# A change to a kernel

A Trainium2 kernel in raw Bass. Each change is traced through the code before it is run; then its result is given, and at the end why.

## The inputs

From the reference program:

~~~python
D_MODEL = 1024
BATCH = 1
SEQ = 256
DEPTH = 2
N_MIXERS = 2
SB_HEADS = 16
SB_HEAD_DIM = D_MODEL // SB_HEADS
SB_BLOCK = 128
RET_HEADS = 4
RET_QK_DIM = D_MODEL // RET_HEADS
RET_V_DIM = 2 * D_MODEL // RET_HEADS
RET_CHUNK = 128
ROPE_BASE = 10000.0
MLP_HIDDEN = 4 * D_MODEL
RMS_EPS = 1e-6
GN_EPS = 1e-6
N_SB_LAYERS = (DEPTH + N_MIXERS - 1) // N_MIXERS
N_RET_LAYERS = DEPTH // N_MIXERS
F32 = jnp.float32
DEPTH_2 = 1
N_META = 16
BLOCK = 128
PAD = BLOCK - N_META
EPS = 1e-6
NEG_INF = -1e30
H_A = 8
DK_A = 128
DV_A = 128
CONV_K = 4
CHUNK = 64
H_B = 8
DH_B = 128
FORGET_BIAS = 2.0
N_KEYS = 128
N_EXPERTS = N_KEYS * N_KEYS
H_P = 8
D_QP = 256
TOPK = 16
PEER_BLOCK = 256
A_QK = H_A * DK_A
A_V = H_A * DV_A
B_W = H_B * DH_B
BRANCH_W = A_V
CONV_CH = 2 * A_QK + A_V
IN_SIZES = (CONV_CH, A_V, H_A, H_A, 3 * B_W, H_B, 2 * D_MODEL)
IN_COLS = 2 * A_QK + 2 * A_V + 2 * H_A + 3 * B_W + H_B + 2 * D_MODEL
_drawn_inputs = setup_inputs
def setup_inputs(seed=0):
    out = dict(first_inputs(seed))
    for name, value in second_inputs(seed + 1).items():
        if name != "x":
            out[name + "_2"] = value
    return out
def setup_inputs(seed=0):
    import zlib
    import numpy as np
    out = dict(_drawn_inputs(seed))
    spreads = {}
    factors = {'norm_mix_2': 4.606,
     'o_norm_a_2': 8.0,
     'q_norm_b_2': 8.0,
     'k_norm_b_2': 8.0,
     'f_bias_2': 4.861,
     'norm_ffn_2': 8.0,
     'peer_wq_2': 4.04,
     'peer_sub_keys_2': 3.98,
     'expert_u_2': 4.446,
     'expert_v_2': 4.003}
    for name, (base, spread) in spreads.items():
        noise = np.random.default_rng([zlib.crc32(name.encode()), seed]).standard_normal(out[name].shape)
        drawn = base * np.exp(spread * noise) if base else spread * noise
        out[name] = jnp.asarray(drawn.astype(out[name].dtype))
    for name, factor in factors.items():
        out[name] = (out[name] * factor).astype(out[name].dtype)
    return out
~~~

## The kernel

This version passes the check below. Parts that the changes do not touch are left out, as marked.

~~~python
from contextlib import ExitStack
import numpy as np
import concourse.bass as bass
from concourse import mybir
F32 = mybir.dt.float32
F32R = mybir.dt.float32r
I32 = mybir.dt.int32
U32 = mybir.dt.uint32
ALU = mybir.AluOpType
ACT = mybir.ActivationFunctionType
AX = mybir.AxisListType.X
P = 128
D = 1024
KD = D // P
S = 256
NT = S // P
# ... lines 17 to 25 left out
KEYS, TOPK, PEER_H = 128, 16, 8
EPS = 1e-6
BANK = 512
BLK = 2048
SLOTS = 2
PARTS = 2
NUV = 16
# ... lines 33 to 40 stand in the diff
ROWS_K = BLK // BANK
LN_EXP = "natural_log_exp_and_others"
TILES = [(0, META), (META, P), (META + P, P)]
AT_ONCE = ("ident", "ones", "from_here", "g_mix0", "g_mix1", "g_mlp0", "g_mlp1", "g_mixer", "g_peer_cols")
FIRST_BLOCK = ("sb_keep", "sb_cap", "cos", "sin", "decay", "g_final")
PEER_ONLY = ("g_peer", "keys", "iota")
# ... lines 47 to 57 left out
def weight_stream(a):
    w_in = a["w_in_2"][0]
    at = np.cumsum([0, CONV_CH, D, H2, H2, CONV_CH, H2, 2 * D])
    sb, ret = a["w_sb_in"][0], a["w_ret_in"][0]
    parts = [
# ... lines 63 to 76 left out
    where, at = {}, 0
# ... lines 78 to 87 left out
    before = (p < f)
# ... lines 89 to 128 left out
        self.sem, self.start, self.total = nc.alloc_semaphore(name), {}, 0
# ... lines 130 to 132 left out
    def at(self, stage, k):
        return self.start[stage] + k
class Steps:
    def __init__(self, nc, name):
        self.sem, self.n = nc.alloc_semaphore(name), 0
    def of(self, ins):
        ins.then_inc(self.sem, 1)
# ... lines 140 to 143 left out
        self.name, self.first, self.n = name, first, n
COLS = (("mlp_up0", 16), ("ret_qk", 8), ("mlp_up1", 16), ("conv", 12), ("branch_b", 4), ("queries", 8))
STREAM = (("sb_v", 4), ("sb_qk", 8), ("sb_out", 4), ("mlp_up0", 16), ("mlp_down0", 16), ("ret_qk", 8), ("ret_vg", 16),
          ("ret_out", 8), ("mlp_up1", 16), ("mlp_down1", 16), ("conv", 12), ("fa_qkv", 12), ("delta_z", 4),
          ("gates", 8), ("branch_a", 4), ("branch_b", 4), ("mix_out", 4), ("queries", 8))
N_BLOCKS = sum(n for _, n in STREAM)
HALVES = {"sb_v": 2, "sb_out": 2, "mlp_down0": 2, "ret_out": 2, "mlp_down1": 2, "mix_out": 2}
# ... lines 151 to 153 left out
HALF_BLOCKS = [(name, s, sub) for name, n in (("fa_qkv", 12), ("delta_z", 4), ("gates", 8), ("branch_a", 4))
# ... lines 155 to 167 left out
ROW_BUFFER, ROW_TURN, ROW_PRIOR = [], [], []
# ... lines 169 to 181 left out
SCORE_BANK = (0, 1, 2, 3, 0, 2, 3, 2)
class Program:
    def __init__(self, nc, ins, out, where):
        self.nc, self.ins, self.out, self.where = nc, ins, out, where
# ... lines 186 to 188 left out
    def place(self, name, shape, dt=F32):
        n = 4 * int(np.prod(shape[1:]))
        t = self.nc.alloc_sbuf_tensor_at(name, shape, dt, offset=self.top)
        self.top += (n + 31) // 32 * 32
        self.most = max(self.most, self.top)
        return t
    def place_constants(self, group):
        t = self.place("sb_" + group, [P, self.ins["constants_" + group].shape[1]])
        for name, (rows, at, n) in self.where[group].items():
            self.C[name] = t[0:rows, at:at + n]
        return t
    def memory(self):
# ... lines 201 to 203 left out
        self.psum = nc.alloc_psum_tensor("banks", [P, 8 * BANK], F32)
        slots = self.top
        self.raw = [self.place(f"weights{s}", [P, BLK]) for s in range(SLOTS)]
        self.w_hi = [self.place(f"weights_hi{s}", [P, BLK], F32R) for s in range(SLOTS)]
        self.w_lo = [self.place(f"weights_lo{s}", [P, BLK], F32R) for s in range(SLOTS)]
# ... lines 209 to 214 left out
        self.rstd = self.place("rstd", [P, 4])
# ... lines 216 to 281 left out
        at = self.top
# ... lines 283 to 298 left out
        at = self.top
# ... lines 300 to 303 left out
        at = self.top
# ... lines 305 to 311 left out
        self.scores = self.place("key_scores", [P, NT, 2 * PEER_H * KEYS])
        self.queries = self.place("queries", [P, 2, 2, S])
        self.pick_from = self.place("pick_from", [P, 2 * KEYS])
        rest = self.top
        self.pick_rest = self.place("pick_rest", [P, 2 * KEYS])
        self.top = rest
        self.hot = self.place("hot", [P, 2, TOPK, TOPK])
        self.best = self.place("best", [P, 2, TOPK])
        self.best_at = self.place("best_at", [P, 2, TOPK], U32)
        self.best_atf = self.place("best_atf", [P, 2, TOPK])
        self.cand_at = self.place("cand_at", [P, TOPK], U32)
# ... lines 323 to 328 stand in the diff
        self.gate = self.place("gate", [P, UNITS, TOPK])
        self.act_in = self.place("act_in", [P, UNITS, TOPK])
        self.coef = self.place("coef", [P, UNITS, TOPK])
        self.diag = self.place("diag", [P, TOPK, P])
        self.uv = [self.place(f"uv_rows{j}", [P, 2 * D]) for j in range(EARLY)]
        self.top = slots
        slots_of = [self.place(f"uv_rows{EARLY + j}", [P, 2 * D]) for j in range(3 * SLOTS)]
        self.ahead = self.uv[EARLY - AHEAD:]
        self.uv = self.uv[:EARLY - AHEAD] + slots_of[:SLOTS] + self.ahead + [slots_of[j] for j in (2, 4, 3, 5)]
# ... lines 338 to 342 left out
    def signals(self):
# ... lines 344 to 346 left out
        self.now_landed = nc.alloc_semaphore("now_landed")
        self.always_landed = nc.alloc_semaphore("always_landed")
        self.first_landed = nc.alloc_semaphore("first_landed")
# ... lines 350 to 360 stand in the diff
        self.st, at = {}, 0
        for name, n in STREAM:
            self.st[name] = Dense(name, at, n)
            at += n
        self.freed_v, self.freed_a = s("cols_banks_freed_by_vector"), s("cols_banks_freed_by_scalar")
# ... lines 366 to 376 left out
        for name, halves in HALVES.items():
# ... lines 378 to 380 left out
        self.rooted = s("roots_made")
# ... lines 382 to 434 left out
                 "back": 3, "A": 3, "T0": 3, "B": 13, "M": 15, "M1": 15, "Z": 15, "T": 15, "ks": 2,
                 "rhs": 2, "pv": 3, "vn": 3, "sp": 2, "po": 2, "state": 2, "out": 2}
        self.d = {n: s("d_" + n) for n in names}
        for group in range(2):
            for n, k in names.items():
                self.d[n].plan(group, k)
        self.half_made, self.fill_moved = nc.alloc_semaphore("half_blocks_made"), nc.alloc_semaphore("half_blocks_moved")
        self.z_gated = nc.alloc_semaphore("z_gated")
        self.fa_turned, self.fa_gain = nc.alloc_semaphore("fa_v_turned"), nc.alloc_semaphore("fa_gain")
        self.fa_v_put = nc.alloc_semaphore("fa_v_put")
        self.branch_hi = nc.alloc_semaphore("branch_hi_made")
# ... lines 446 to 457 stand in the diff
        return self.psum[:, b * BANK:b * BANK + width]
    def banks(self, first, n, width=BANK):
        return self.psum[:, first * BANK:(first + n) * BANK].rearrange("p (b n) -> p b n", b=n)[:, :, 0:width]
    def sync_blocks(self):
        w, own = self.ins["weights"], N_BLOCKS - AHEAD
        for b in range(own):
            if b == own - 1:
                self.sp.wait_ge(self.rows_done.sem, self.rows_done.at("mix_out", 4))
                self.sync_ahead(own)
                self.sync_ahead(own + 1)
            if b >= SLOTS:
                self.sp.wait_ge(self.lo_made, PARTS * (b - SLOTS + 1))
            self.sp.dma_start(self.raw[b % SLOTS][:, :], w[b]).then_inc(self.block_full[b % SLOTS], 16)
        self.sync_ahead(own + 2)
        self.sync_ahead(own + 3)
    def sync_ahead(self, b):
        j = b - (N_BLOCKS - AHEAD)
        self.sp.dma_start(self.ahead[j][:, :], self.ins["weights"][b]).then_inc(self.ahead_full[j], 16)
    def landing(self, b):
        j = b - (N_BLOCKS - AHEAD)
        if j >= 0:
            return self.ahead[j], (self.ahead_full[j], 16)
        return self.raw[b % SLOTS], (self.block_full[b % SLOTS], 16 * (b // SLOTS + 1))
    def scalar_split(self, b):
        if b >= N_BLOCKS:
            return
        n = BLK // PARTS
        raw, landed = self.landing(b)
        self.act.wait_ge(*landed)
        if b >= SLOTS:
            self.act.wait_ge(self.blocks_read, b - SLOTS + 1)
# ... lines 489 to 513 stand in the diff
        self.pe.matmul(out, wh, xl, start=False, stop=False)
        return self.pe.matmul(out, wl, xh, start=False, stop=last)
    def cols_freed(self, name, s):
        if name in PUT and s % 2 == 0:
            return self.freed_v.sem, self.freed_v.at(name, s // 2 + 1)
        return self.freed_a.sem, self.freed_a.at(name, s // 2 + 1 if name in PUT else s + 1)
    def tensor_cols(self, name, x, width, turned=None, s0=0, s1=None):
        pe, st = self.pe, self.st[name]
        xh, xl = x
        for s in range(s0, s1 or st.n):
            b = st.first + s
            pe.wait_ge(self.lo_made, PARTS * (b + 1))
# ... lines 526 to 536 left out
            mm.then_inc(self.blocks_read, 1)
# ... lines 538 to 543 left out
    def tensor_rows(self, name, n_k, x, turned=None, ready=None, between=None):
        pe, st, halves = self.pe, self.st[name], HALVES[name]
        per_half = n_k // ROWS_K
        for u in range(halves):
            for kb in range(per_half):
                b = st.first + u * per_half + kb
                last = u == halves - 1 and kb == per_half - 1
# ... lines 551 to 558 left out
                pe.wait_ge(self.lo_made, PARTS * (b + 1))
# ... lines 560 to 571 left out
                mm.then_inc(self.blocks_read, 1)
        if turned:
            for t in range(NT):
                pe.wait_ge(self.rows_done.sem, self.rows_done.at(name, NT * (halves - 1) + t + 1))
# ... lines 576 to 603 left out
    def scalar_rows(self, name, turned=None, gain=None):
        st = self.st[name]
        last = st.first + st.n - 1
# ... lines 607 to 611 left out
    def vector_rows(self, name, n_k, evac, turned=None, gain=None):
        st, halves = self.st[name], HALVES[name]
        per_half = n_k // ROWS_K
        for u in range(halves):
            for kb in range(per_half):
                b = st.first + u * per_half + kb
                last = u == halves - 1 and kb == per_half - 1
                if last and turned:
                    self.vector_turned(turned, gain, 0, KD // 2)
                if kb == per_half - 1:
                    self.dve.wait_ge(self.tile0.sem, self.tile0.at(name, u + 1))
                    evac(u, 0, self.rows_bank(name, u, 0)).then_inc(self.rows_done.sem, 1)
                    self.dve.wait_ge(self.blocks_read, b + 1)
# ... lines 625 to 631 stand in the diff
            dve.wait_ge(self.tile0.sem, self.tile0.at(name, u + 1))
            self.add_to_h(u, 0, self.rows_bank(name, u, 0)).then_inc(self.rows_done.sem, 1)
            if u:
                self.vector_turned(turned, gain, 0, KD // 2)
            dve.wait_ge(self.blocks_read, b + u + 1)
# ... lines 637 to 640 left out
    def scalar_turned(self, name, gain, k0, k1):
        for k in range(k0, k1):
            self.act.wait_ge(self.turned.sem, self.turned.at(name, k + 1))
            self.act.activation(self.x[0][:, k, 0:S], self.turned_bank(name, k), ACT.Copy, scale=gain[:, k:k + 1]).then_inc(self.turned_hi.sem, 1)
    def vector_turned(self, name, gain, k0, k1):
        for k in range(k0, k1):
            self.dve.wait_ge(self.turned_hi.sem, self.turned_hi.at(name, k + 1))
            self.dve.scalar_tensor_tensor(self.x[1][:, k, 0:S], self.turned_bank(name, k), gain[:, k:k + 1], self.x[0][:, k, 0:S], ALU.mult,
                                          ALU.subtract).then_inc(self.turned_lo.sem, 1)
# ... lines 650 to 655 left out
    def scalar_put(self, name, dst, width):
        st = self.st[name]
        for s in range(st.n):
            self.act.wait_ge(self.blocks_read, st.first + s + 1)
            self.scalar_split(st.first + s + SLOTS)
            if s % 2 == 1:
                self.act.activation(dst[:, 2 * s:2 * s + 2, :], self.cols_bank(name, s, width), ACT.Copy).then_inc(self.freed_a.sem, 1)
    def vector_put(self, name, dst, width):
        st = self.st[name]
        for s in range(st.n):
            self.dve.wait_ge(self.blocks_read, st.first + s + 1)
            self.vector_split(st.first + s + SLOTS)
            if s % 2 == 0:
                self.dve.tensor_copy(dst[:, 2 * s:2 * s + 2, :], self.cols_bank(name, s, width)).then_inc(self.freed_v.sem, 1)
# ... lines 670 to 681 left out
    def gpsimd_roots(self, name):
        pool, r = self.pool, self.stat
        for t in range(NT):
# ... lines 685 to 690 left out
            pool.tensor_tensor(self.rstd[:, t:t + 1], r[:, 4 + t:5 + t], self.power[:, :], ALU.pow).then_inc(self.rooted.sem, 1)
    def vector_diag(self, name, roots):
        self.dve.wait_ge(self.rooted.sem, self.rooted.at(name, 1))
        self.dve.tensor_scalar(self.diag_root[0][:, :], self.C["ident"][:, :], roots[:, 0:1], None, ALU.mult).then_inc(self.diag_v.sem, 1)
    def scalar_diag(self, name, roots):
        self.act.wait_ge(self.rooted.sem, self.rooted.at(name, 2))
        self.act.activation(self.diag_root[1][:, :], self.C["ident"][:, :], ACT.Copy, scale=roots[:, 1:2]).then_inc(self.diag_a.sem, 1)
# ... lines 698 to 707 left out
    PAIRS = SB_H // 2
# ... lines 709 to 721 left out
        for part in range(4):
# ... lines 723 to 738 left out
        for part in range(4):
            self.tensor_stick_out(1, part)
        self.tensor_turn_rest("sb_out", "mlp0")
    def tensor_stick_block(self, i, part):
        pe, sub, key = self.pe, part % 2, part // 2
        b = self.st["sb_qk"].first + 2 * i + key
        if sub == 0:
            pe.wait_ge(self.lo_made, PARTS * (b + 1))
# ... lines 747 to 753 left out
        if sub:
            mm.then_inc(self.blocks_read, 1)
    def tensor_stick_out(self, kb, part):
        pe, t, u = self.pe, part % 2, part // 2
        b = self.st["sb_out"].first + 2 * kb + u
        if t == 0:
            pe.wait_ge(self.lo_made, PARTS * (b + 1))
# ... lines 761 to 774 left out
        if t == 1:
            mm.then_inc(self.blocks_read, 1)
        if kb == 1 and part == 2:
            self.tensor_turn_first("sb_out", "mlp0")
    def tensor_stick_logits(self, c):
# ... lines 780 to 790 left out
        mm.then_inc(self.attention["scores"].sem, 1)
# ... lines 792 to 812 left out
    def scalar_stick(self):
# ... lines 814 to 817 left out
        act.dma_start(self.t_first[:, :], self.ins["constants_first"]).then_inc(self.first_landed, 16)
# ... lines 819 to 823 left out
        act.activation(self.junk_a[:, 0:S], self.bank(0, S), ACT.Copy, scale=SB_D ** -0.5).then_inc(self.roots_moved.sem, 1)
# ... lines 825 to 827 left out
        for i in range(1, 5):
            c = 2 * (i - 1)
            act.wait_ge(self.blocks_read, qk + 2 * i)
            act.activation(self.sb_qk[:, 8 + c:10 + c, :], self.bank(5).rearrange("p (two n) -> p two n", two=2),
                           ACT.Copy).then_inc(self.sb_put_k, 1)
# ... lines 833 to 842 left out
        last = self.PAIRS - 1
# ... lines 844 to 850 left out
        act.dma_start(self.t_always[:, :], self.ins["constants_always"]).then_inc(self.always_landed, 16)
        act.dma_start(self.meta[:, :], self.ins["meta"]).then_inc(self.meta_landed, 16)
    def scalar_stick_soft(self, c):
        act = self.act
        act.wait_ge(*self.attended("scores", "sb", c + 1))
        if c >= 3:
            act.wait_ge(*self.attended("differences", "sb", c - 2))
        if c == 0:
            act.wait_ge(self.rooted.sem, self.rooted.at("sb", NT))
        z = self.banks(6, 2, 384)
        act.activation(self.sb_z[:, c % 3, :, 0:S], z[:, :, 0:S], ACT.Copy, scale=self.rstd[:, 0:1])
        act.activation(self.sb_z[:, c % 3, :, S:384], z[:, :, S:384], ACT.Copy, scale=self.rstd[:, 1:2]).then_inc(self.attention["moved"].sem, 1)
# ... lines 863 to 869 left out
    def scalar_stick_out(self, c):
        self.act.wait_ge(*self.attended("values", "sb", c + 1))
        self.act.activation(self.sb_o[0][:, c, :], self.bank(2 * (c % 2), S), ACT.Copy).then_inc(self.sb_out_hi, 1)
    def vector_stick(self):
# ... lines 874 to 879 left out
        dve.wait_ge(self.rooted.sem, self.rooted.at("sb", NT))
        for t in range(NT):
            dve.tensor_scalar(self.diag_root[t][:, :], self.C["ident"][:, :], self.rstd[:, t:t + 1], None, ALU.mult).then_inc(self.diag_v.sem, 1)
# ... lines 883 to 905 left out
        last = self.PAIRS - 1
# ... lines 907 to 960 left out
        st = self.st[up]
# ... lines 962 to 976 left out
        st = self.st[up]
# ... lines 978 to 1043 left out
        mm.then_inc(self.attention["scores"].sem, 1)
# ... lines 1045 to 1081 left out
    def scalar_retention(self):
# ... lines 1083 to 1086 left out
        for hd in range(RET_H):
            for gate, dst, func, put in ((0, self.ret_v, ACT.Copy, self.ret_v_put), (1, self.ret_g, ACT.Silu, self.ret_g_put)):
# ... lines 1089 to 1092 left out
                for t in range(NT):
                    act.activation(dst[:, t, self.head_columns(hd)], self.bank(4 + 2 * gate + t), func,
                                   scale=self.rstd[:, t:t + 1]).then_inc(put, 1)
# ... lines 1096 to 1113 left out
        both = self.ret_qk[:, o:o + 4, :].rearrange("p (h two) n -> p h two n", two=2)
# ... lines 1115 to 1128 left out
        dve, st, vg, out = self.dve, self.st["ret_qk"], self.st["ret_vg"].first, self.st["ret_out"].first
# ... lines 1130 to 1215 left out
        dve, st = self.dve, self.st["mlp_down1"]
# ... lines 1217 to 1250 left out
        act, st = self.act, self.st["mlp_down1"]
# ... lines 1252 to 1338 left out
        at = slice(quarter * QUARTER, quarter * QUARTER + H2)
# ... lines 1340 to 1367 left out
    def vector_lam(self, i):
        dve, C, row, step = self.dve, self.C, self.row, self.v_step
        def then(ins):
            step.of(ins)
            dve.wait_ge(step.sem, step.n)
# ... lines 1373 to 1433 left out
        act.activation(squares, squares, ACT.Exp, scale=-0.5).then_inc(self.rms_ready.sem, 1)
    def tensor_conv(self):
        pe, st = self.pe, self.st["conv"]
# ... lines 1437 to 1464 left out
        act, pad, st = self.act, CONV_K - 1, self.st["conv"]
# ... lines 1466 to 1499 left out
    def vector_conv(self):
        dve, pad, st, step = self.dve, CONV_K - 1, self.st["conv"], self.v_step
        w = self.C["conv"].rearrange("p (c k) -> p c k", k=CONV_K)
        for s in range(st.n):
# ... lines 1504 to 1506 left out
            for tap in range(pad):
                for sub in range(2):
# ... lines 1509 to 1512 left out
                    ins = dve.scalar_tensor_tensor(out, x, wt, out, ALU.mult, ALU.add)
# ... lines 1514 to 1532 left out
    def each(self, constant, n, at=0):
# ... lines 1534 to 1549 left out
        name, s, sub = HALF_BLOCKS[i]
        return name, s, sub, self.st[name].first + s
    def fill_made(self, i):
        name, s, sub, b = self.fill(i)
# ... lines 1554 to 1556 left out
        name, s, sub, b = self.fill(i)
# ... lines 1558 to 1573 left out
        name, s, sub, b = self.fill(i)
# ... lines 1575 to 1585 left out
        name, s, sub, b = self.fill(i)
# ... lines 1587 to 1595 left out
    def tensor_delta(self, group):
# ... lines 1597 to 1640 left out
        for lvl in range(1, 7):
            for t in self.active(lvl):
                n, i, half = TILES[t][1], self.level_count(lvl, t), P // 2
# ... lines 1644 to 1663 left out
            for t in self.active(lvl):
                n, i, half = TILES[t][1], self.level_count(lvl, t), P // 2
# ... lines 1666 to 1756 left out
    def vector_delta(self, group):
        dve, d, step = self.dve, self.d, self.v_step
        q, k, v = self.group_qkv(group)
        last = self.d_last
# ... lines 1761 to 1783 left out
        for t, (c, n) in enumerate(TILES):
# ... lines 1785 to 1789 left out
            first = dve.tensor_tensor(at, kk[:, 0:HG * n].rearrange("p (h n) -> p h n", h=HG), self.d_gam[0:n, :, tile], ALU.mult)
# ... lines 1791 to 1796 left out
            dve.tensor_tensor(at, at, self.each("earlier", n), ALU.mult).then_inc(d["masked"].sem, 1)
# ... lines 1798 to 1872 left out
    def tensor_outs(self):
# ... lines 1874 to 1876 left out
        pe.wait_ge(self.fill_moved, 24)
# ... lines 1878 to 1910 left out
    def scalar_branch_hi(self, c):
        heads = slice(2 * c, 2 * c + 2)
        self.act.wait_ge(self.rms_scaled.sem, self.rms_scaled.at("outs", 8 + c + 1))
        self.act.activation(self.branch[0][0][:, heads, :], self.delta_outputs()[:, heads, :], ACT.Copy).then_inc(self.branch_hi, 1)
    def vector_branch_lo(self, c):
        heads = slice(2 * c, 2 * c + 2)
        self.dve.wait_ge(self.branch_hi, c + 1)
        self.dve.tensor_tensor(self.branch[0][1][:, heads, :], self.delta_outputs()[:, heads, :], self.branch[0][0][:, heads, :],
                               ALU.subtract).then_inc(self.branch_lo, 1)
    def vector_outs(self):
# ... lines 1921 to 1927 left out
        for t, (c, n) in enumerate(TILES):
            for half in range(2):
                dve.wait_ge(self.fa_turned, j + 1)
                dve.tensor_copy(self.fa_v[0:n, t, half * 512:half * 512 + 512], self.bank(j)[0:n, :]).then_inc(self.fa_v_put, 1)
# ... lines 1932 to 1951 left out
    def tensor_forgetting(self):
        pe, C = self.pe, self.C
        q, k = self.fa_qkv[:, 0:H2, :], self.fa_qkv[:, H2:2 * H2, :]
        for i in range(H2 + 2):
            if i < H2:
# ... lines 1957 to 1966 left out
                mm.then_inc(self.attention["scores"].sem, 1)
# ... lines 1968 to 1996 left out
    def scalar_forgetting(self):
        act, fs = self.act, self.fa_stat
        for i in range(H2 + 3):
# ... lines 2000 to 2006 left out
            if h >= 0:
                act.wait_ge(*self.attended("outputs", "fa", h + 1))
                act.activation(self.branch[1][0][:, h, 0:S], self.spent(1)[:, h // HG, h % HG, :], ACT.Copy).then_inc(self.branch_hi, 1)
# ... lines 2010 to 2021 left out
    def vector_forgetting(self):
        dve, C, step, fs = self.dve, self.C, self.v_step, self.fa_stat
        for i in range(H2 + 3):
            if 1 <= i <= H2:
# ... lines 2026 to 2029 left out
                dve.tensor_tensor(y, self.bank(FILL_BANK, S), y, ALU.mult).then_inc(self.fill_moved, 1)
            if i < H2:
                dve.wait_ge(*self.attended("scores", "fa", i + 1))
# ... lines 2033 to 2061 left out
            if h >= 0:
                dve.wait_ge(self.branch_hi, 4 + h + 1)
                dve.tensor_tensor(self.branch[1][1][:, h, 0:S], self.spent(1)[:, h // HG, h % HG, :], self.branch[1][0][:, h, 0:S],
                                  ALU.subtract).then_inc(self.branch_lo, 1)
# ... lines 2066 to 2069 left out
        self.tensor_rows("mix_out", KD, self.branch[0], "peer",
                         lambda kb: (self.cols_done_v.sem, self.cols_done_v.at("branch_b", 2 * kb + 2)))
    def scalar_merge(self):
        act, st = self.act, self.st["branch_b"]
        act.activation(self.y[1][:, :, :], self.y[1][:, :, :], ACT.Sigmoid).then_inc(self.gates_b, 1)
        for s in range(st.n):
            self.scalar_split(st.first + s + SLOTS)
            act.wait_ge(self.merged, s + 1)
            if s == 0:
                act.dma_start(self.t_peer[:, :], self.ins["constants_peer"]).then_inc(self.peer_landed, 16)
            act.activation(self.branch[0][0][:, 2 * s:2 * s + 2, :], self.y[0][:, 2 * s:2 * s + 2, :], ACT.Copy).then_inc(self.merged_hi, 1)
        self.scalar_rows("mix_out", "peer", self.C["g_peer_cols"])
    def vector_merge(self):
        dve, y, step, st = self.dve, self.y, self.v_step, self.st["branch_b"]
        self.vector_split(st.first - 1 + SLOTS)
        dve.wait_ge(self.fill_moved, len(HALF_BLOCKS))
        dve.wait_ge(self.gates_b, 1)
        for s in range(st.n):
            at = slice(2 * s, 2 * s + 2)
            dve.wait_ge(self.blocks_read, st.first + s + 1)
            dve.tensor_tensor(y[1][:, at, :], self.cols_bank("branch_b", s, S), y[1][:, at, :], ALU.mult).then_inc(self.y_gated, 1)
            dve.wait_ge(self.y_gated, s + 1)
            dve.tensor_tensor(y[0][:, at, :], y[0][:, at, :], y[1][:, at, :], ALU.add).then_inc(self.merged, 1)
            self.vector_split(st.first + s + SLOTS)
            dve.wait_ge(self.merged_hi, s + 1)
            dve.tensor_tensor(self.branch[0][1][:, at, :], y[0][:, at, :], self.branch[0][0][:, at, :],
                              ALU.subtract).then_inc(self.cols_done_v.sem, 1)
        dve.wait_ge(self.h_normed, 2)
# ... lines 2098 to 2111 stand in the diff
                    mm = pe.matmul(ps[:, o:o + KEYS], self.queries[:, s % 2, j, t * P:(t + 1) * P], keys[:, c * KEYS:(c + 1) * KEYS],
                                   start=True, stop=True)
            mm.then_inc(self.keyed, 1)
        xh, xl = self.x
# ... lines 2116 to 2123 stand in the diff
            w = [y[b % SLOTS][:, :].rearrange("p (k n) -> p k n", k=KD) for y in (self.w_hi, self.w_lo)]
            for sub in range(2):
                f = slice(sub * P, (sub + 1) * P)
                for k in range(KD):
                    if s == 0 and sub == 0:
# ... lines 2129 to 2148 stand in the diff
        if n == UNITS * TOPK - 1:
# ... lines 2150 to 2155 stand in the diff
                           start=(u < NT and k == 0), stop=(u >= UNITS - NT and k == TOPK - 1), skip_group_check=True)
            if n == UNITS * TOPK - 1 and half == 0:
                mm.then_inc(self.first_half, 1)
        mm.then_inc(self.added, 1)
    def query_bank(self, s, sub):
        return self.bank(4 + 2 * (s % 2) + sub, S)
    def scalar_experts(self):
# ... lines 2163 to 2178 stand in the diff
            if s == 3:
                self.scalar_gate(0)
            if s == 5:
                self.scalar_group(0, 0, 0, FIRST_ROWS)
        scored(st.n - 1)
        self.scalar_gate(1)
        for u in range(UNITS):
            for g, (k0, k1) in enumerate(GROUPS[u]):
# ... lines 2187 to 2194 left out
    def scalar_group(self, u, g, k0, k1):
        act = self.act
        act.wait_ge(self.dots, u * TOPK + k1)
        act.activation(self.coef[:, u, k0:k1], self.act_in[:, u, k0:k1], ACT.Gelu).then_inc(self.gelu, 1)
        act.wait_ge(self.coefs, sum(len(x) for x in GROUPS[:u]) + g + 1)
        for k in range(k0, k1):
            n = u * TOPK + k
            if n >= TOPK and (k % 4 == 0 or k == k0):
                act.wait_ge(self.added, n - TOPK + min(4 - k % 4, k1 - k))
            act.activation(self.diag[:, k, :], self.C["ident"][:, :], ACT.Copy, scale=self.coef[:, u, k:k + 1]).then_inc(self.diags, 1)
    def vector_experts(self):
        dve, st = self.dve, self.st["queries"]
        self.vector_squares("peer", self.tokens[:, 0, :])
# ... lines 2208 to 2226 stand in the diff
                self.vector_choose(1, "halves")
            elif s == 6:
                self.vector_choose(1, "pairs")
                self.vector_choose(1, "index")
            if s == 2:
                dve.wait_ge(self.peer_landed, 16)
                for t in range(NT):
                    dve.wait_ge(self.rooted.sem, self.rooted.at("peer", t + 1))
# ... lines 2235 to 2237 left out
        for u in range(UNITS):
            for g, (k0, k1) in enumerate(GROUPS[u]):
# ... lines 2240 to 2243 left out
                if g == 2 * int(u == 0) and u + NT < UNITS:
                    for part in self.CHOICE:
                        self.vector_choose(u + NT, part)
                if g == 1 and u == UNITS - 1:
                    self.vector_sum(0)
        self.vector_sum(1)
    def vector_sum(self, t):
        for half in range(2):
            f = slice(half * BANK, (half + 1) * BANK)
            if t == NT - 1 and half == 0:
                self.dve.wait_ge(self.first_half, 1)
            else:
                self.dve.wait_ge(self.added, (UNITS - NT + t + 1) * TOPK)
            self.dve.tensor_tensor(self.h[:, t, f], self.h[:, t, f], self.bank(2 * t + half), ALU.add).then_inc(self.final, 1)
    CHOICE = ("halves", "pairs", "index")
    def vector_choose(self, u, part):
        dve, step, i, t = self.dve, self.v_step, u // NT, u % NT
        w2 = self.pick_rest
        def then(ins):
            step.of(ins)
            dve.wait_ge(step.sem, step.n)
        def top16(values, rest, val, idx):
            then(dve.max(val[:, 0:8], values))
            step.of(dve.max_index(idx[:, 0:8], val[:, 0:8], values))
            then(dve.match_replace(rest, val[:, 0:8], values, NEG))
# ... lines 2269 to 2276 stand in the diff
        if part == "pairs":
            self.vector_pairs(u, then, top16)
            return
        step.of(dve.tensor_scalar(self.part[:, 0, :], self.cand_at[:, :], 4, None, ALU.logical_shift_right))
        then(dve.tensor_scalar(self.part[:, 1, :], self.cand_at[:, :], TOPK - 1, None, ALU.bitwise_and))
        then(dve.tensor_copy(self.partf[:, :, :], self.part[:, :, :]))
        for j in range(2):
            then(dve.tensor_tensor(self.hot[:, j], self.C["iota"][:, None, :].to_broadcast([P, TOPK, TOPK]),
# ... lines 2285 to 2290 stand in the diff
        dve.tensor_scalar(self.soft[:, u, 0:1], self.cand[:, u, 0:1], -1.0, None, ALU.mult).then_inc(self.neg_top, 1)
    def vector_pairs(self, u, then, top16):
        dve, w, w2 = self.dve, self.pick_from, self.pick_rest
        then(dve.tensor_copy(self.best_atf[:, :, :], self.best_at[:, :, :]))
        then(dve.tensor_tensor(w[:, :].rearrange("p (a b) -> p a b", a=TOPK), self.best[:, 0, :, None].to_broadcast([P, TOPK, TOPK]),
                               self.best[:, 1, None, :].to_broadcast([P, TOPK, TOPK]), ALU.add))
        top16(w[:, :], w2[:, :], self.cand[:, u, :], self.cand_at)
    def vector_dots(self, u, k0, k1):
        dve, t = self.dve, u % NT
        for k in range(k0, k1):
            n = u * TOPK + k
            rows = self.uv[ROW_BUFFER[n]][:, 0:D]
            dve.wait_ge(self.uv_in[ROW_BUFFER[n]], 16 * ROW_TURN[n])
            dve.tensor_tensor_reduce(rows, rows, self.tokens[:, t, :], 1.0, 0.0, ALU.mult, ALU.add,
                                     self.act_in[:, u, k:k + 1]).then_inc(self.dots, 1)
    def vector_coefs(self, u, g, k0, k1):
# ... lines 2307 to 2311 left out
        dve.wait_ge(self.gelu, sum(len(x) for x in GROUPS[:u]) + g + 1)
        dve.scalar_tensor_tensor(self.coef[:, u, k0:k1], self.coef[:, u, k0:k1], self.soft[:, u, 2:3], self.gate[:, u, k0:k1],
                                 ALU.mult, ALU.mult).then_inc(self.coefs, 1)
# ... lines 2315 to 2326 stand in the diff
                elif n in (EARLY + SLOTS, AGAIN + FIRST_ROWS):
                    pool.wait_ge(self.blocks_read, N_BLOCKS - (n < AGAIN))
                if ROW_PRIOR[n] is not None:
# ... lines 2330 to 2335 stand in the diff
        self.sync_blocks()
        rows = self.out.rearrange("o (t p) d -> t p (o d)", p=P)
        for t in range(NT):
            for half in range(2):
                f = slice(half * BANK, (half + 1) * BANK)
                sp.wait_ge(self.final, 2 * t + half + 1)
# ... lines 2342 to 2359 left out
    def scalar_program(self):
        act = self.act
        act.dma_start(self.t_now[:, :], self.ins["constants_now"]).then_inc(self.now_landed, 16)
# ... lines 2363 to 2378 left out
        act.wait_ge(self.rows_done.sem, self.rows_done.at("mix_out", 4))
        self.scalar_experts()
    def vector_program(self):
# ... lines 2382 to 2401 left out
        dve.wait_ge(self.rows_done.sem, self.rows_done.at("mix_out", 4))
# ... lines 2403 to 2434 left out
def kernel(**inputs):
# ... lines 2436 to 2439 left out
    ins = {name: nc.dram_tensor(name, v.shape, mybir.dt.from_np(v.dtype), kind="ExternalInput").ap()
# ... lines 2441 to 2445 left out
~~~

## The check

Each version is built for the chip and then run in the instruction-level simulator with its race detector on. The run must end, and the outputs must be finite and agree with the reference within bounds. A version can fail by a data race, a semaphore race, a deadlock, NaN or inf, wrong values, a read of memory that it has not written, or a refusal by the build. The simulator fills memory that was never written with NaN and refuses most reads of bytes that still belong to an earlier tile. The race detector takes semaphore waits and drains, with what follows from them, as order. Queue order serves between TensorE's matmuls and transposes, except in the row-tile case below; on another engine it does not order a compute instruction's write after an earlier compute instruction's read, whatever the distance. It also counts as data races, when nothing orders them, two engines on one PSUM bank and 32-partition quadrant, reads included; two matmuls from different row tiles of one tiling mode into one bank and quadrant; and two Pool instructions in which different Q7 cores both read or both write the same 16 partitions, the cores being counted from each operand's start partition. A wait on an engine's compute instruction covers its earlier compute instructions. Most reads of SBUF or PSUM bytes last written under another tensor's name are refused, padding included.

## Change 1, to the kernel above

~~~diff
--- before.py
+++ after.py
@@ -33,8 +33,9 @@
 EARLY = 9
 AHEAD = 4
 FIRST_ROWS = 4
+APART = 6
 UNITS = PEER_H * NT
-GROUPS = [((0, 4), (4, 8), (8, 16))] + [((0, 8), (8, 16))] * (UNITS - 2) + [((0, 4), (4, 8), (8, 10), (10, 12), (12, 14), (14, 15), (15, 16))]
+GROUPS = [((0, 4), (4, 8), (8, 16))] + [((0, 8), (8, 16))] * (UNITS - 2) + [((0, 4), (4, 8), (8, TOPK - APART), (TOPK - APART, TOPK - APART // 2), (TOPK - APART // 2, TOPK))]
 NEG = -1.0e30
 QUARTER = P // 4
 COLS_W = BLK // KD
@@ -323,6 +324,8 @@
         self.part = self.place("part", [P, 2, TOPK], U32)
         self.partf = self.place("partf", [P, 2, TOPK])
         self.half_index = self.place("half_index", [P, 2, TOPK])
+        self.half_twice = self.place("half_index_twice", [P, 2, APART])
+        self.index_apart = self.place("index_apart", [P, 2, APART], I32)
         self.soft = self.place("soft", [P, UNITS, 3])
         self.cand = self.place("top", [P, UNITS, TOPK])
         self.index = self.place("index", [P, UNITS, TOPK], I32)
@@ -350,11 +353,10 @@
         self.meta_landed = nc.alloc_semaphore("meta_landed")
         self.peer_landed = nc.alloc_semaphore("peer_landed")
         self.stored = nc.alloc_semaphore("stored")
-        self.block_full = [nc.alloc_semaphore(f"block_full{i}") for i in range(SLOTS)]
-        self.ahead_full = [nc.alloc_semaphore(f"block_ahead_full{i}") for i in range(AHEAD)]
+        self.block_full = [nc.alloc_semaphore(f"block_full_then_half_row{i}") for i in range(SLOTS)]
+        self.ahead_full = [nc.alloc_semaphore(f"block_ahead_full_then_half_row{i}") for i in range(AHEAD)]
         self.hi_made = nc.alloc_semaphore("block_hi_made")
         self.lo_made = nc.alloc_semaphore("block_lo_made")
-        self.lo_by_pool = nc.alloc_semaphore("query_block_lo_halves_by_gpsimd")
         self.blocks_read = nc.alloc_semaphore("blocks_read")
         self.power_set = nc.alloc_semaphore("power_set")
         self.v_step, self.a_step, self.g_step = (Steps(nc, n + "_step") for n in ("vector", "scalar", "gpsimd"))
@@ -446,12 +448,17 @@
         self.branch_lo = nc.alloc_semaphore("branch_lo_made")
         self.y_gated, self.merged = nc.alloc_semaphore("branches_gated"), nc.alloc_semaphore("branches_added")
         self.merged_hi = nc.alloc_semaphore("merged_hi")
+        self.first_query = nc.alloc_semaphore("first_query_half")
         self.first_half = nc.alloc_semaphore("last_row_first_half")
         self.keyed, self.scored = nc.alloc_semaphore("key_products"), nc.alloc_semaphore("key_scores_moved")
         self.uv_in = [nc.alloc_semaphore(f"uv_landed{j}") for j in range(NUV)]
         (self.indexed, self.neg_top, self.gate_exp, self.dots, self.gelu, self.coefs, self.diags, self.added, self.final) = (
             nc.alloc_semaphore(n) for n in ("indices", "neg_top", "gate_exp", "dots", "gelu", "coefs", "diagonals", "rows_added",
                                             "h_final"))
+    def v_in(self, j):
+        if j < AHEAD:
+            return self.ahead_full[j], 2 * 16
+        return self.block_full[j - AHEAD], 16 * ((N_BLOCKS - AHEAD) // SLOTS + 1)
     def attended(self, step, stage, n):
         return self.attention[step].sem, self.attention[step].at(stage, n)
     def bank(self, b, width=BANK):
@@ -489,25 +496,22 @@
         for p in range(PARTS):
             f = slice(p * n, (p + 1) * n)
             self.act.activation(self.w_hi[b % SLOTS][:, f], raw[:, f], ACT.Copy).then_inc(self.hi_made, 1)
-    def vector_split(self, b):
+    def vector_split(self, b, parts=range(PARTS)):
         if b >= N_BLOCKS:
             return
         n = BLK // PARTS
-        for p in range(PARTS):
+        for p in parts:
             f = slice(p * n, (p + 1) * n)
             self.dve.wait_ge(self.hi_made, PARTS * b + p + 1)
             self.dve.tensor_tensor(self.w_lo[b % SLOTS][:, f], self.landing(b)[0][:, f], self.w_hi[b % SLOTS][:, f],
                                    ALU.subtract).then_inc(self.lo_made, 1)
-    def vector_split_rest(self, b):
-        f = slice(BLK // PARTS, BLK)
-        self.dve.wait_ge(self.hi_made, PARTS * (b + 1))
-        self.dve.tensor_tensor(self.w_lo[b % SLOTS][:, f], self.landing(b)[0][:, f], self.w_hi[b % SLOTS][:, f],
-                               ALU.subtract).then_inc(self.lo_made, PARTS)
-    def gpsimd_split_first(self, b):
-        f = slice(0, BLK // PARTS)
-        self.pool.wait_ge(self.hi_made, PARTS * b + 1)
+    def gpsimd_split(self, b, p):
+        n = BLK // PARTS
+        f = slice(p * n, (p + 1) * n)
+        self.pool.wait_ge(self.hi_made, PARTS * b + p + 1)
+        self.pool.wait_ge(self.lo_made, PARTS * b + p)
         self.pool.tensor_tensor(self.w_lo[b % SLOTS][:, f], self.landing(b)[0][:, f], self.w_hi[b % SLOTS][:, f],
-                                ALU.subtract).then_inc(self.lo_by_pool, 1)
+                                ALU.subtract).then_inc(self.lo_made, 1)
     def product(self, out, w, x, first, last):
         (wh, wl), (xh, xl) = w, x
         self.pe.matmul(out, wh, xh, start=first, stop=False)
@@ -625,7 +629,8 @@
                     evac(u, 1, self.rows_bank(name, u, 1)).then_inc(self.rows_done.sem, 1)
                 if last and turned:
                     self.vector_turned(turned, gain, KD // 2, KD)
-                self.vector_split(b + SLOTS)
+                if not (last and name == "mix_out"):
+                    self.vector_split(b + SLOTS)
     def vector_rows_by_k(self, name, n_kb, turned, gain):
         dve, b = self.dve, self.st[name].first + 2 * (n_kb - 1)
         for u in range(2):
@@ -2098,14 +2103,22 @@
         self.vector_rows("mix_out", KD, self.add_to_h, "peer", self.C["g_peer_cols"])
     def tensor_experts(self):
         pe, st, keys = self.pe, self.st["queries"], self.C["keys"]
+        def first_scores(j):
+            if j == 0:
+                pe.wait_ge(self.peer_landed, 16)
+                pe.wait_ge(self.freed_v.sem, self.freed_v.at("queries", 1))
+            else:
+                pe.wait_ge(self.freed_a.sem, self.freed_a.at("queries", 1))
+            for t in range(NT):
+                o = (2 * t + j) * KEYS
+                pe.matmul(self.bank(SCORE_BANK[0])[:, o:o + KEYS], self.queries[:, 0, j, t * P:(t + 1) * P], keys[:, j * KEYS:(j + 1) * KEYS],
+                          start=True, stop=True).then_inc(self.keyed, 1)
         def scores(s):
-            if s == 0:
-                pe.wait_ge(self.peer_landed, 16)
             ps = self.bank(SCORE_BANK[s])
             pe.wait_ge(self.freed_v.sem, self.freed_v.at("queries", s + 1))
             pe.wait_ge(self.freed_a.sem, self.freed_a.at("queries", s + 1))
             if SCORE_BANK[s] in SCORE_BANK[:s]:
-                pe.wait_ge(self.scored, NT * (max(j for j in range(s) if SCORE_BANK[j] == SCORE_BANK[s]) + 1))
+                pe.wait_ge(self.scored, self.scored_at(max(j for j in range(s) if SCORE_BANK[j] == SCORE_BANK[s]), NT - 1))
             for t in range(NT):
                 for j in range(2):
                     o, c = (2 * t + j) * KEYS, 2 * s + j
@@ -2116,8 +2129,6 @@
         for s in range(st.n):
             b = st.first + s
             pe.wait_ge(self.lo_made, PARTS * (b + 1))
-            if s in (2, 3):
-                pe.wait_ge(self.lo_by_pool, s - 1)
             if s >= 2:
                 pe.wait_ge(self.freed_v.sem, self.freed_v.at("queries", s - 1))
                 pe.wait_ge(self.freed_a.sem, self.freed_a.at("queries", s - 1))
@@ -2129,20 +2140,26 @@
                         pe.wait_ge(self.turned_lo.sem, self.turned_lo.at("peer", k + 1))
                     mm = self.product(self.bank(4 + 2 * (s % 2) + sub, S), [y[:, k, f] for y in w],
                                       (xh[:, k, 0:S], xl[:, k, 0:S]), k == 0, k == KD - 1)
+                    if s == 0 and sub == 0 and k == KD - 1:
+                        mm.then_inc(self.first_query, 1)
+                    if s == 0 and sub == 1 and k == 4:
+                        first_scores(0)
             mm.then_inc(self.blocks_read, 1)
             if s == 0:
-                scores(0)
+                first_scores(1)
             elif s >= 2:
                 scores(s - 1)
             if s == st.n - 2:
-                pe.wait_ge(self.scored, NT * 5)
+                pe.wait_ge(self.scored, self.scored_at(4, NT - 1))
                 for k in range(FIRST_ROWS):
                     self.tensor_row(k)
         scores(st.n - 1)
         for n in range(FIRST_ROWS, UNITS * TOPK):
             if n == TOPK:
-                pe.wait_ge(self.scored, NT * PEER_H)
+                pe.wait_ge(self.scored, self.scored_at(PEER_H - 1, NT - 1))
             self.tensor_row(n)
+    def scored_at(self, s, t):
+        return (t + 3 if s == 0 else NT * (s + 1) + t + 1)
     def tensor_row(self, n):
         pe, u, k = self.pe, n // TOPK, n % TOPK
         t = u % NT
@@ -2150,6 +2167,8 @@
             pe.wait_ge(self.diags, n + 1)
         elif k % 2 == 0:
             pe.wait_ge(self.diags, n + 1 + int(k < TOPK - 2 or u < UNITS - 1))
+        if n >= UNITS * TOPK - APART:
+            pe.wait_ge(*self.v_in(n - (UNITS * TOPK - APART)))
         for half in range(2):
             f = slice(D + half * BANK, D + (half + 1) * BANK)
             mm = pe.matmul(self.bank(2 * t + half), self.diag[:, k, :], self.uv[ROW_BUFFER[n]][:, f],
@@ -2163,16 +2182,26 @@
         act, st = self.act, self.st["queries"]
         self.scalar_squares("peer", self.tokens[:, 1, :])
         def scored(s):
-            act.wait_ge(self.keyed, s + 1)
+            act.wait_ge(self.keyed, s + 4)
             for t in range(NT):
                 act.wait_ge(self.rooted.sem, self.rooted.at("peer", t + 1))
                 act.activation(self.scores[:, t, s * 2 * KEYS:(s + 1) * 2 * KEYS], self.bank(SCORE_BANK[s])[:, t * 2 * KEYS:(t + 1) * 2 * KEYS],
                                ACT.Copy, scale=self.rstd[:, t:t + 1]).then_inc(self.scored, 1)
+        def first_scored(j, t):
+            act.wait_ge(self.keyed, NT * j + t + 1)
+            act.wait_ge(self.rooted.sem, self.rooted.at("peer", t + 1))
+            f = slice((2 * t + j) * KEYS, (2 * t + j + 1) * KEYS)
+            act.activation(self.scores[:, t, j * KEYS:(j + 1) * KEYS], self.bank(SCORE_BANK[0])[:, f], ACT.Copy,
+                           scale=self.rstd[:, t:t + 1]).then_inc(self.scored, 1)
         for s in range(st.n):
+            if s == 0:
+                first_scored(0, 0)
             act.wait_ge(self.blocks_read, st.first + s + 1)
             act.activation(self.queries[:, s % 2, 1, :], self.query_bank(s, 1), ACT.Copy).then_inc(self.freed_a.sem, 1)
             if s == 0:
-                scored(0)
+                first_scored(1, 0)
+                first_scored(0, 1)
+                first_scored(1, 1)
             self.scalar_split(st.first + s + SLOTS)
             if s >= 2:
                 scored(s - 1)
@@ -2208,19 +2237,20 @@
         for s in range(st.n):
             if s == 7:
                 self.vector_dots(0, FIRST_ROWS, 2 * FIRST_ROWS)
-            dve.wait_ge(self.blocks_read, st.first + s + 1)
+            if s == 0:
+                dve.wait_ge(self.first_query, 1)
+            else:
+                dve.wait_ge(self.blocks_read, st.first + s + 1)
             dve.tensor_copy(self.queries[:, s % 2, 0, :], self.query_bank(s, 0)).then_inc(self.freed_v.sem, 1)
             if s == 0:
-                self.vector_choose(0, "halves")
-            elif s == 1:
-                self.vector_choose(0, "index")
-            if s < 2:
-                self.vector_split_rest(st.first + s + SLOTS)
+                self.vector_split(st.first + 1, (0,))
+                for part in self.CHOICE:
+                    self.vector_choose(0, part)
             else:
+                if s == 1:
+                    dve.wait_ge(self.lo_made, PARTS * (st.first + s + SLOTS))
                 self.vector_split(st.first + s + SLOTS)
-            if s == 0:
-                self.vector_choose(0, "pairs")
-            elif s == 4:
+            if s == 4:
                 self.vector_dots(0, 0, FIRST_ROWS)
             elif s == 5:
                 self.vector_coefs(0, 0, 0, FIRST_ROWS)
@@ -2269,8 +2299,11 @@
             then(dve.max(val[:, 8:16], rest))
             then(dve.max_index(idx[:, 8:16], val[:, 8:16], rest))
         if part == "halves":
-            dve.wait_ge(self.scored, NT * i + t + 1)
+            if u:
+                dve.wait_ge(self.scored, self.scored_at(i, t) if i else 2 * NT)
             for j in range(2):
+                if u == 0:
+                    dve.wait_ge(self.scored, j + 1)
                 f = slice(i * 2 * KEYS + j * KEYS, i * 2 * KEYS + (j + 1) * KEYS)
                 top16(self.scores[:, t, f], w2[:, j * KEYS:(j + 1) * KEYS], self.best[:, j, :], self.best_at[:, j, :])
             return
@@ -2285,6 +2318,13 @@
                                    self.partf[:, j, :, None].to_broadcast([P, TOPK, TOPK]), ALU.is_equal))
             then(dve.tensor_tensor(self.hot[:, j], self.hot[:, j], self.best_atf[:, j, None, :].to_broadcast([P, TOPK, TOPK]), ALU.mult))
         then(dve.tensor_reduce(self.half_index[:, :, :], self.hot[:, :, :, :], AX, ALU.add))
+        if u == UNITS - 1:
+            two = self.half_twice
+            then(dve.tensor_scalar(two[:, :, :], self.half_index[:, :, TOPK - APART:TOPK], 2.0, None, ALU.mult))
+            for half in range(2):
+                if half:
+                    then(dve.tensor_scalar(two[:, 1, :], two[:, 1, :], 1.0, None, ALU.add))
+                then(dve.scalar_tensor_tensor(self.index_apart[:, half, :], two[:, 0, :], float(KEYS), two[:, 1, :], ALU.mult, ALU.add))
         dve.scalar_tensor_tensor(self.index[:, u, :], self.half_index[:, 0, :], float(KEYS), self.half_index[:, 1, :], ALU.mult,
                                  ALU.add).then_inc(self.indexed, 1)
         dve.wait_ge(self.indexed, u + 1)
@@ -2315,12 +2355,13 @@
     def gpsimd_experts(self):
         pool = self.pool
         self.gpsimd_roots("peer")
-        for s in range(2):
-            self.gpsimd_split_first(self.st["queries"].first + s + SLOTS)
-        pool.wait_ge(self.lo_by_pool, 2)
+        first = self.st["queries"].first
+        self.gpsimd_split(first + 1, 1)
+        for p in range(PARTS):
+            self.gpsimd_split(first + SLOTS, p)
         for u in range(UNITS):
             pool.wait_ge(self.indexed, u + 1)
-            for k in range(TOPK):
+            for k in range(TOPK - APART if u == UNITS - 1 else TOPK):
                 n = u * TOPK + k
                 if EARLY - AHEAD <= n < EARLY + SLOTS:
                     pool.wait_ge(self.lo_made, PARTS * (N_BLOCKS - AHEAD - SLOTS + n - (EARLY - AHEAD) + 1))
@@ -2330,6 +2371,15 @@
                     pool.wait_ge(self.added, ROW_PRIOR[n] + 1)
                 pool.indirect_dma_start(self.uv[ROW_BUFFER[n]][:, :], None, self.ins["expert_uv"],
                                         bass.IndirectOffsetOnAxis(ap=self.index[:, u, k:k + 1], axis=0)).then_inc(self.uv_in[ROW_BUFFER[n]], 16)
+        halves = self.ins["expert_uv"].rearrange("n (two d) -> (n two) d", two=2)
+        for half in range(2):
+            for j in range(APART):
+                n = UNITS * TOPK - APART + j
+                if half == 0:
+                    pool.wait_ge(self.added, ROW_PRIOR[n] + 1)
+                pool.indirect_dma_start(self.uv[ROW_BUFFER[n]][:, half * D:(half + 1) * D], None, halves,
+                                        bass.IndirectOffsetOnAxis(ap=self.index_apart[:, half, j:j + 1], axis=0)).then_inc(
+                                            self.v_in(j)[0] if half else self.uv_in[ROW_BUFFER[n]], 16)
     def sync_program(self):
         sp = self.sp
         sp.dma_start(self.h[:, :, :], self.ins["x"].rearrange("o (t p) d -> p (o t) d", p=P)).then_inc(self.x_landed, 16)
~~~

### Trace

1. Hunks in order.
- `APART = 6`; the last unit's groups become (0,4), (4,8), (8,10), (10,13), (13,16).
- New SBUF `half_twice`, `index_apart`, each [P,2,6].
- `block_full` and `ahead_full` renamed; `lo_by_pool` removed; `first_query` added.
- `v_in(j)`: `ahead_full[j]` at 32 for j<4, otherwise `block_full[j-4]` at 16·((N_BLOCKS−4)//2+1).
- `vector_split` takes `parts`; `gpsimd_split(b, p)` increments `lo_made` and waits on it.
- `vector_rows` drops the last split of `mix_out`.
- TensorE: `first_scores(j)` into bank 0, four `keyed` increments; `scored_at`; `tensor_row` waits on `v_in`.
- ScalarE: `first_scored(j, t)`; `keyed` wait becomes s+4.
- VectorE: `first_query` wait, split reordering, new `scored` waits, `index_apart` arithmetic.
- GpSimd: three splits; the last six rows gathered in two halves.

2. Numbers. STREAM sums to 4+8+4+16+16+8+16+8+16+16+12+12+4+8+4+4+4+8 = 168, so `queries` has first = 160. `mix_out` holds blocks 156–159, and its last trip used to split block 161. UNITS·TOPK = 256.

3. `lo_made` chain. Block 160 is split on trip b=158, giving 322. At s=0 VectorE splits (161,0), giving 323. Pool (161,1) waits `lo_made` ≥ 323, giving 324. Pool (162,0) waits 324, giving 325; (162,1) waits 325, giving 326. VectorE at s=1 waits 2·(160+1+2) = 326, then splits 163, giving 328. Could two engines increment out of turn? Each increment stands behind a wait for the previous value, so every value has one producer. TensorE waits 322, 324, 326, 328 for s=0..3, which matches. The Pool splits write disjoint columns on partitions 0–127 from start 0, and each also waits for its predecessor. `w_lo[0]` for 162 is overwritten after `hi_made` ≥ 325, which follows ScalarE's `blocks_read` ≥ 161.

4. Is there a cycle? VectorE at s=0 waits `first_query` (TensorE needs only `lo_made` 322 and `turned_lo`), copies, splits (161,0), then waits `scored` ≥ 1. ScalarE's `first_scored(0,0)` waits `keyed` ≥ 1, which needs `freed_v` 1 from that copy. ScalarE then waits `blocks_read` 161 and raises `freed_a`; `first_scores(1)` follows. `hi_made` for 161 comes from `scalar_rows`, whose body is left out. The printed waits form no cycle. The VectorE copy reads bank 4 while sub 1 writes bank 5: separate banks.

5. Counts. `keyed`: 1,2 for (j0,t0), (j0,t1); 3,4 for (j1,t0), (j1,t1); `scores(s)` makes 4+s, matching `s + 4`. `scored`: (0,0)=1, (1,0)=2, (0,1)=3, (1,1)=4; `scored(s)` tile t gives 4+2(s−1)+t+1 = 2(s+1)+t+1, equal to `scored_at`. `scored_at(0,1)` = 4. For u=0 the waits 1 and 2 are right; for u=1 the wait 4 is right. All counts agree.

6. Bank 0 in `first_scores(0)`. The loop `for t in range(NT)` issues two matmuls into `self.bank(SCORE_BANK[0])`, bank 0: t=0 at columns 0:128 with `keyed` → 1, t=1 at o = 2·128, columns 256:384, with `keyed` → 2. Both outputs cover 128 partitions, all four quadrants. ScalarE's `first_scored(0, 0)` does `act.wait_ge(self.keyed, NT * j + t + 1)`, which is 1, then waits `rooted`, then reads bank 0 columns 0:128. Is the t=1 matmul ordered against that read? The wait of 1 covers the t=0 matmul and earlier ones, not the later one. In the other direction, TensorE has no wait between the two matmuls, so t=1 does not wait for `scored`. The `rooted` wait comes from `gpsimd_roots`, which precedes these matmuls and carries no order from them. The Trainium skill, "PSUM — Partial Sum Buffer", states that two engines on one bank and quadrant collide even at disjoint columns, and the check counts this as a data race. A TensorE write and a ScalarE read of bank 0 are therefore unordered on every schedule.

7. The same pattern for j=1. `first_scored(0,0)` precedes the `freed_a` copy on ScalarE, and `first_scores(1)` waits `freed_a` 1, so that read is covered. But `first_scored(1, 0)` waits `keyed` ≥ 3 and reads columns 128:256, while the (j1,t1) matmul, `keyed` 4, writes columns 384:512 of bank 0. `first_scored(0, 1)` waits only 2 and follows on the queue with knowledge of 3. Both reads are unordered against matmul 4. The earlier version raised `keyed` once, after all four matmuls, so its reads could not overlap a write. This is a second and third instance of the conflict in step 6.

8. Accumulation in bank 5. `first_scores(0)` is inserted at sub 1, k=4 with `start=True` into bank 0. The Trainium skill, "PSUM — Partial Sum Buffer", says the first-matmul flag clears bits only in the bank holding the output, so the open group in bank 5 is untouched. Each score matmul is start and stop, so clearing bank 0 loses nothing.

9. `v_in`. `ahead_full[j]` stands at 16 after its weight block; the half-row adds 16, giving 32. `block_full`: 164 own blocks, 82 per slot, 1312; the wait is 16·83 = 1328. Earlier waits on these semaphores (16, up to 1312) precede Pool's gathers through `lo_made` and `blocks_read`. Half 0 raises `uv_in` once, as the full gather did, so `ROW_TURN` holds; `vector_dots` reads 0:D only. The half-1 writes follow the `added` waits on Pool's queue. `ROW_PRIOR` is left out.

10. Index arithmetic. Row r = 128a+b; the halves view needs 2r and 2r+1. `two` holds 2a, 2b; 2a·128 + 2b = 2r, and after the +1, 2r+1. The maximum is 32767, exact in fp32. Each step sits behind `then`, and `indexed` for u=15 follows, so Pool's wait of 16 covers `index_apart`. Both new tensors are written before being read; growth is 128 bytes a partition.

11. New groups: TensorE at u=15, k=12 waits `diags` for k=13, which lies in group (13,16) and depends on dots and gelu, with `added` waits 16 rows back; no cycle in the printed lines.

12. Weighing. Semaphore counts, the split chain and the indices close. The bank-0 overlap of step 6 has no wait in either direction and arises at the first query block, before anything in the half-row gathers. The race detector should report a PSUM bank conflict between `first_scored(0, 0)` and the t=1 matmul of `first_scores(0)`.

Verdict before the run: it fails with a data race (chance of passing: 10 in 100).

### Result

The version failed with a data race.

~~~text
PsumBankConflict: PSUM bank conflict (core 0): Activation READ(banks) and the earlier PE WRITE(banks) both use PSUM bank 0, partitions 0-31, and nothing orders them: the earlier instruction is PE instruction #7167 and engine Activation is only synchronized with PE instructions through #7166.
Prior Instruction I-8353 :  PE Matmult out=[dt.float32@banks_set+256:[[4096, 128], [1, 128]]] in=[dt.float32@sb_peer_142_set+1024:[[3088, 128], [1, 128]], dt.float32@queries_145_set+128:[[1024, 128], [1, 128]]] start_tensor_calc=True stop_tensor_calc=True tile_size=(128, 128) tile_position=(0, 0)  update:S[key_products]++1
Current Instruction I-11103 : ACT Activation wait:S[roots_made]>=10 out=[dt.float32@key_scores_144_set:[[4096, 128], [1, 128]]] in=[dt.float32@banks_set:[[4096, 128], [1, 128]], 0, dt.float32@rstd_59_set:[[4, 128], [1, 1]], 0] func=ActivationFunctionType.Copy  update:S[key_scores_moved]++1
~~~

## Trying a fix

Steps 6 and 7 found it. `Activation READ` is `first_scored(0, 0)`, synchronized through PE #7166; PE #7167, at `banks_set+256`, is the t=1 matmul. `NT * j + t + 1` counts too few matmuls; each read must wait for its j pair, 2 or 4.

~~~diff
--- before.py
+++ after.py
@@ -2189,5 +2189,5 @@
                                ACT.Copy, scale=self.rstd[:, t:t + 1]).then_inc(self.scored, 1)
         def first_scored(j, t):
-            act.wait_ge(self.keyed, NT * j + t + 1)
+            act.wait_ge(self.keyed, NT * (j + 1))
             act.wait_ge(self.rooted.sem, self.rooted.at("peer", t + 1))
             f = slice((2 * t + j) * KEYS, (2 * t + j + 1) * KEYS)
~~~

The waits become 2 for j=0 and 4 for j=1, so no matmul of a pair is left unordered against a read of bank 0. The later pair stands behind `freed_a`, raised after `first_scored(0, 0)` on ScalarE's queue. TensorE issues each pair without needing a read between its two matmuls, so no cycle appears. The main risk is a second fault in the half-row gathers, which rest on `ROW_PRIOR` and other left-out lines. Chance of passing: 84 in 100.

The patched version stopped with an error in the simulator.

~~~text
RuntimeError: Attempt to update semaphore #109 block_ahead_full_then_half_row0 in software dma but it must start at 0 and instead its value is 16
~~~

### A second try, on top of the first

The bank 0 conflict no longer shows; a fault it hid does. The message says a software DMA may first raise a semaphore only from 0, but `block_ahead_full_then_half_row0` stands at 16. `sync_ahead` raised it by 16 from `self.sp`; then `v_in(0)[0]` passes that same `ahead_full[0]` to Pool's half-1 gather. All six slots share the slip: `ahead_full[0..3]` hold 16 each and `block_full[0..1]` hold 16·82 = 1312. Step 9 counted targets only. The repair can use semaphores that only Pool's DMAs raise. Each row's `uv_in` is one and needs no new allocation. Both halves then share it, so Pool must wait for 16·`ROW_TURN[n]` before issuing half 1; otherwise half 1 could fill the count in `vector_dots`. TensorE waits for 16 more.

~~~diff
--- before.py
+++ after.py
@@ -354,6 +354,6 @@
         self.peer_landed = nc.alloc_semaphore("peer_landed")
         self.stored = nc.alloc_semaphore("stored")
-        self.block_full = [nc.alloc_semaphore(f"block_full_then_half_row{i}") for i in range(SLOTS)]
-        self.ahead_full = [nc.alloc_semaphore(f"block_ahead_full_then_half_row{i}") for i in range(AHEAD)]
+        self.block_full = [nc.alloc_semaphore(f"block_full{i}") for i in range(SLOTS)]
+        self.ahead_full = [nc.alloc_semaphore(f"block_ahead_full{i}") for i in range(AHEAD)]
         self.hi_made = nc.alloc_semaphore("block_hi_made")
         self.lo_made = nc.alloc_semaphore("block_lo_made")
@@ -457,7 +457,6 @@
                                             "h_final"))
     def v_in(self, j):
-        if j < AHEAD:
-            return self.ahead_full[j], 2 * 16
-        return self.block_full[j - AHEAD], 16 * ((N_BLOCKS - AHEAD) // SLOTS + 1)
+        n = UNITS * TOPK - APART + j
+        return self.uv_in[ROW_BUFFER[n]], 16 * (ROW_TURN[n] + 1)
     def attended(self, step, stage, n):
         return self.attention[step].sem, self.attention[step].at(stage, n)
@@ -2378,7 +2377,9 @@
                 if half == 0:
                     pool.wait_ge(self.added, ROW_PRIOR[n] + 1)
+                else:
+                    pool.wait_ge(self.uv_in[ROW_BUFFER[n]], 16 * ROW_TURN[n])
                 pool.indirect_dma_start(self.uv[ROW_BUFFER[n]][:, half * D:(half + 1) * D], None, halves,
                                         bass.IndirectOffsetOnAxis(ap=self.index_apart[:, half, j:j + 1], axis=0)).then_inc(
-                                            self.v_in(j)[0] if half else self.uv_in[ROW_BUFFER[n]], 16)
+                                            self.uv_in[ROW_BUFFER[n]], 16)
     def sync_program(self):
         sp = self.sp
~~~

Only Pool gathers raise `uv_in` in the printed lines, so its first software use starts at 0. Half 1's increments follow those that `vector_dots` counts, and TensorE's target is one gather higher. All six half-0 gathers are issued before any half-1 wait, so Pool cannot block itself. The six rows likely have distinct buffers; a shared one would break these counts. A fault in the rearranged source or its indices could still show, a smaller risk. Chance of passing: 85 in 100.

The patched version passed the check.

The run confirms both patches together, not on a chip. The first patched run tested the `keyed` line alone: the bank conflict did not return before that run stopped. The old count `NT * j + t + 1` is below its pair's count only at t = 0; at t = 1 it equals the new one. Both faults are cured. Given up: reads between a pair's matmuls, each row's half 1 in flight beside its half 0, and the reuse of the block semaphores. No run tested the new Pool wait alone. "Step 9 counted targets only" is false: it also ordered earlier waits. Distinct buffers were a guess, for the lines that fill `ROW_BUFFER`, `ROW_TURN` and `ROW_PRIOR` are left out.

## Why change 1 failed

The rule for the first fault, in the message and in the Trainium skill, "PSUM — Partial Sum Buffer": two engines must be kept apart per bank and quadrant, even at disjoint columns. Before the change, one `mm.then_inc(self.keyed, 1)` after all four matmuls protected the reads.

The rule for the second, in the second message: a semaphore in a software DMA must start at 0; the Trainium skill, "DMA: Bandwidth & Descriptors", puts it more widely: dedicate one semaphore for DMA, which must be 0 at its first DMA use. The simulator's message applies it to the first software DMA on a semaphore, here one that SP's DMA had already raised to 16. Before the change, the printed lines raised `block_full` and `ahead_full` from SP's queue only, and Pool's gathers raised `uv_in`.

A chip is exposed to the bank conflict too (not run): by the PSUM page, if read and write overlap in time, the run ends with status 1004 and the reader mostly gets wrong data.

The trace in hindsight. Step 6 decided the first failure, naming the pair in the message. Its remark that `gpsimd_roots` precedes these matmuls is not supported, since no printed wait orders them so; the step needs only that the `rooted` wait carries no order from the t=1 matmul. One sentence of step 3 is false as written: VectorE's split (161,0) and its second split of block 163 do not wait on `lo_made` for the previous value, they only follow it on VectorE's own queue; the counts of that step hold. The conflicts of step 7 were not reported; the patched version closes them with the same line. Step 9 has its targets, 32 and 1328, right, but missed that a semaphore raised by SP's DMAs and not standing at 0 cannot serve Pool's software DMAs, and the patched version leaves those targets behind. Step 4 rested on the left-out body of `scalar_rows`, step 9 on the left-out `ROW_PRIOR` and `ROW_TURN`, and step 11 on `ROW_PRIOR` as well. The patched version keeps the lines of steps 3, 10 and 11, and those of step 4 but for the `keyed` wait of `first_scored(0,0)`, now 2 in place of 1, and its pass bears out the kept counts and indices in the simulator.

To carry over. When a change moves a semaphore increment from the last matmul into a PSUM bank onto each matmul so that another engine can read earlier, check that every matmul into that bank and quadrant is either covered by the reader's wait or itself held until the read is done; disjoint columns do not separate them. When a change reuses a semaphore for a Pool gather, check also what has raised it before: a matching target is not enough, for it must stand at 0 at its first software DMA.
